# A change to a kernel

A Trainium2 kernel in Tile for eight cores. Each change is traced through the code before it is run; then its result is given, and at the end why.

## The inputs

From the reference program:

~~~python
D_MODEL = 1024
BATCH = 1
SEQ = 1024
DEPTH = 1
GRID_W = 64
CTX_LEN = 256
EPS = 1e-6
LRU_WIDTH = 1024
LRU_HEADS = 16
LRU_HEAD_DIM = LRU_WIDTH // LRU_HEADS
LRU_CONV = 4
LRU_C = 8.0
SSD_WIDTH = 1024
SSD_HEAD_DIM = 64
SSD_HEADS = SSD_WIDTH // SSD_HEAD_DIM
SSD_GROUPS = 2
SSD_STATE = 128
SSD_CONV = 4
SSD_CHUNK = 128
SSD_CONV_DIM = SSD_WIDTH + 2 * SSD_GROUPS * SSD_STATE
D_MIX = LRU_WIDTH + SSD_WIDTH
D_IN = 2 * LRU_WIDTH + SSD_WIDTH + SSD_CONV_DIM + 2 * SSD_HEADS
D_FF = 3 * D_MODEL
FFN_CONV = 3
kernel_name = "hybrid_rglru_ssd_convffn_prefix_ctx"
_first_inputs = setup_float32
_narrow_inputs = setup_float32
~~~

The reference program's inputs, by name, type and shape, before any split over the cores:

~~~text
x: bfloat16 [1, 1024, 1024]
c: bfloat16 [1, 1024]
ctx: bfloat16 [1, 256, 1024]
c_ctx: bfloat16 [1024]
ada_w: bfloat16 [1, 1024, 6144]
ada_b: bfloat16 [1, 6144]
norm1_g: bfloat16 [1, 1024]
w_in: bfloat16 [1, 1024, 4640]
lru_conv_w: bfloat16 [1, 4, 1024]
lru_conv_b: bfloat16 [1, 1024]
lru_wa: bfloat16 [1, 2, 16, 64, 64]
lru_ba: bfloat16 [1, 2, 1024]
lru_wx: bfloat16 [1, 2, 16, 64, 64]
lru_bx: bfloat16 [1, 2, 1024]
lru_lambda: bfloat16 [1, 2, 1024]
ssd_conv_w: bfloat16 [1, 4, 1536]
ssd_conv_b: bfloat16 [1, 1536]
ssd_a_log: bfloat16 [1, 2, 16]
ssd_dt_bias: bfloat16 [1, 2, 16]
ssd_d: bfloat16 [1, 16]
ssd_norm_g: bfloat16 [1, 1024]
w_out: bfloat16 [1, 2048, 1024]
norm2_g: bfloat16 [1, 1024]
ffn_w_up: bfloat16 [1, 1024, 6144]
ffn_conv_w: bfloat16 [1, 3, 6144]
ffn_conv_b: bfloat16 [1, 6144]
ffn_w_down: bfloat16 [1, 3072, 1024]
final_norm_g: bfloat16 [1024]
~~~

## The kernel

This version passes the check below.

~~~python
from contextlib import ExitStack
import concourse.bass as bass
import concourse.tile as tile
from concourse import mybir
BF = mybir.dt.bfloat16
F32 = mybir.dt.float32
AF = mybir.ActivationFunctionType
OP = mybir.AluOpType
ALL = ("core_a", "core_b", "hbm")
RG = [list(range(8))]
EPS = 1e-6
def input_shard_spec():
    return {
        "x": (None, ALL, None),
        "c": (None, ALL),
        "ctx": (None, ALL, None),
        "c_ctx": (ALL,),
        "ada_w": (None, ALL, None),
        "lru_conv_w": (None, None, ALL),
        "lru_conv_b": (None, ALL),
        "lru_wa": (None, None, ALL, None, None),
        "lru_ba": (None, None, ALL),
        "lru_wx": (None, None, ALL, None, None),
        "lru_bx": (None, None, ALL),
        "lru_lambda": (None, None, ALL),
        "ssd_a_log": (None, None, ALL),
        "ssd_dt_bias": (None, None, ALL),
        "ssd_d": (None, ALL),
    }
def kernel(tc, ins, outs):
    nc = tc.nc
    V, S, G, T, SP = nc.vector, nc.scalar, nc.gpsimd, nc.tensor, nc.sync
    out = outs[0]
    HALVES = ((0, 512), (512, 512))
    PARTS = ((0, 512), (512, 256), (768, 256))
    ORDERED = {mybir.EngineType.Activation, mybir.EngineType.DVE, mybir.EngineType.PE, mybir.EngineType.Pool}
    def gather(*moves, pattern="R p f -> S p R f", kind="repeat"):
        with tc.collective(replica_groups=RG, shared_outs=[m[0] for m in moves], sems=len(moves)) as cc:
            sems = list(cc.sems)
            incs = [cc.remote_dma_broadcast_einops(m[0], m[1], remote_sem=sem, **{kind: (m + (pattern,))[2]}) for m, sem in zip(moves, sems)]
            for m, sem, inc in zip(moves, sems, incs):
                cc.wait_inc(sem, inc, acquire=[m[0]])
    def exchange(dst, src):
        gather((dst, src), pattern="R p S f -> S p R f", kind="rearrange")
    with ExitStack() as es:
        P = es.enter_context(tc.sbuf_pool(name="p", bufs=1, side="left"))
        left, right, start = ExitStack(), ExitStack(), ExitStack()
        cnt = [0]
        def sb(shape, dt=BF, name=None, pool=None):
            cnt[0] += 1
            return (pool or P).tile(shape, dt, name=name or f"t{cnt[0]}")
        w_out = sb([128, 16, 1024], BF, "w_out")
        lruo = sb([128, 8, 128], BF, "lruo")
        ssdo = sb([128, 8, 128], BF, "ssdo")
        lrur = sb([128, 8, 128], BF, "lrur")
        ssdr = sb([128, 8, 128], BF, "ssdr")
        G1 = sb([128, 1024], BF, "G1")
        G2 = sb([128, 1024], BF, "G2")
        gfin = sb([128, 1024], BF, "gfin")
        x_sb = sb([128, 1024], BF, "x_sb")
        x1 = sb([128, 1024], F32, "x1")
        M = left.enter_context(tc.sbuf_pool(name="mix", bufs=1, side="left"))
        EP = right.enter_context(tc.sbuf_pool(name="early", bufs=1, side="right"))
        w_in = sb([128, 8, 580], BF, "w_in", EP)
        hl = [sb([128, 8, 64], BF, "hl0", EP), sb([128, 8, 96], BF, "hl1", EP)]
        ev = [sb([128, 8, 8, 64], BF, "ev0", EP), sb([128, 8, 8, 96], BF, "ev1", EP)]
        sa = start.enter_context(tc.sbuf_pool(name="sA", bufs=1, side="right"))
        bcd = es.enter_context(tc.tile_pool(name="dram", bufs=1, space=bass.MemoryType.DRAM)).tile([512, 1280], BF, name="bcd")
        es.enter_context(tc.manual_schedule(engines={mybir.EngineType.SP}))
        craw = sb([128, 2], BF, "craw")
        scr = sb([128, 8], F32, "scr")
        ada1 = sb([128, 2048], BF, "ada1", sa)
        ctx_sb = sb([32, 1024], BF, "ctx_sb", sa)
        rows1 = sb([56, 128], BF, "rows1")
        rows = sb([64, 128], BF, "rows")
        fcw = sb([4, 768], BF, "fcw")
        SP.dma_start(out=craw[:, 0:1], in_=ins["c"][0, :].unsqueeze(1))
        SP.dma_start(out=craw[:, 1:2], in_=ins["c_ctx"][:].unsqueeze(1))
        SP.dma_start(out=ada1[:], in_=ins["ada_w"][0, :, 0:2048])
        SP.dma_start(out=x_sb[:], in_=ins["x"][0])
        SP.dma_start(out=ctx_sb[:], in_=ins["ctx"][0, :, :])
        SP.dma_start(out=rows1[0:48, :], in_=ins["ada_b"][0, :].rearrange("(k p) -> k p", p=128))
        SP.dma_start(out=rows1[48:56, :], in_=ins["norm1_g"][0, :].rearrange("(k p) -> k p", p=128))
        pid = SP.partition_id()
        wv = ins["w_in"][0, :, :].rearrange("(k p) n -> p k n", p=128)
        BC, LU, XS, ZZ, LG = 0, 68, 196, 324, 452
        bco = 1024 + 256 * ((pid // 2) % 2) + 128 * (pid // 4) + 64 * (pid % 2)
        SP.dma_start(out=w_in[:, :, BC:BC + 64], in_=wv[:, :, bass.ds(bco + 3072, 64)])
        for i in range(2):
            SP.dma_start(out=w_in[:, :, 64 + 2 * i:66 + 2 * i], in_=wv[:, :, bass.ds(4608 + 16 * i + 2 * pid, 2)])
        V.memset(rows[:], 0.0)
        SP.dma_start(out=rows[0:4, :], in_=ins["lru_conv_w"][0, :, :])
        SP.dma_start(out=rows[4:5, :], in_=ins["lru_conv_b"][:, :])
        SP.dma_start(out=rows[5:7, :], in_=ins["lru_ba"][0, :, :])
        SP.dma_start(out=rows[7:9, :], in_=ins["lru_bx"][0, :, :])
        SP.dma_start(out=rows[9:11, :], in_=ins["lru_lambda"][0, :, :])
        SP.dma_start(out=rows[11:19, :], in_=ins["norm2_g"][0, :].rearrange("(k p) -> k p", p=128))
        SP.dma_start(out=rows[19:27, :], in_=ins["ssd_norm_g"][0, :].rearrange("(k p) -> k p", p=128))
        SP.dma_start(out=w_in[:, :, LU:LU + 128], in_=wv[:, :, bass.ds(128 * pid, 128)])
        SP.dma_start(out=rows[27:31, :], in_=ins["ssd_conv_w"][0, :, bass.ds(128 * pid, 128)])
        SP.dma_start(out=rows[31:32, :], in_=ins["ssd_conv_b"][:, bass.ds(128 * pid, 128)])
        SP.dma_start(out=rows[32:36, 0:64], in_=ins["ssd_conv_w"][0, :, bass.ds(bco, 64)])
        SP.dma_start(out=rows[36:37, 0:64], in_=ins["ssd_conv_b"][:, bass.ds(bco, 64)])
        smb = sb([128, 10], BF, "smb")
        SP.dma_start(out=smb[:, 0:4], in_=ins["ssd_a_log"][0].rearrange("d h -> (d h)").partition_broadcast(128))
        SP.dma_start(out=smb[:, 4:8], in_=ins["ssd_dt_bias"][0].rearrange("d h -> (d h)").partition_broadcast(128))
        SP.dma_start(out=smb[:, 8:10], in_=ins["ssd_d"][0].partition_broadcast(128))
        wblk = sb([128, 2, 2, 128], BF, "wblk")
        G.memset(wblk[:], 0.0)
        for h in range(2):
            for g, nm in enumerate(("lru_wa", "lru_wx")):
                SP.dma_start(out=wblk[64 * h:64 * h + 64, :, g, 64 * h:64 * h + 64], in_=ins[nm][0, :, h].rearrange("d i j -> i d j"))
        ident = sb([128, 128], BF, "ident")
        ones = sb([128, 128], BF, "ones")
        G.memset(ones[:], 1.0)
        def sel(o, op, sign=1):
            G.affine_select(out=o, in_=ones[:], compare_op=op, fill=0.0, base=0, pattern=[[-sign, 128]], channel_multiplier=sign)
        sel(ident[:], OP.is_equal)
        mk = sb([128, 2, 128], BF, "mk")
        sel(mk[:, 0, :], OP.is_ge, -1)
        sel(mk[:, 1, :], OP.is_ge)
        sl = sb([128, 2, 128], BF, "sl")
        sel(sl[:, 0, :], OP.is_gt)
        sel(sl[:, 1, :], OP.is_gt, -1)
        cols = sb([128, 64], F32, "cols")
        c1 = sb([128, 56], F32, "c1")
        A1 = sb([128, 8, 2], F32, "A1")
        A2 = sb([128, 8], F32, "A2")
        mod2 = sb([128, 32], F32, "mod2")
        cs = sb([128, 2], BF, "cs")
        dgs = sb([128, 8, 128], BF, "dgs")
        dgb = sb([64, 4, 64], BF, "dgb")
        kt = sb([128, 2], F32, "kt")
        kc = sb([128, 2], F32, "kc")
        kcn = sb([128, 2], F32, "kcn")
        aexp = sb([128, 4], F32, "aexp")
        dsk = sb([128, 1], F32, "dsk")
        back = sb([128, 1], F32, "back")
        SEL = sb([96, 32], BF, "SEL")
        NSEL = sb([96, 32], BF, "NSEL")
        NEG = sb([128, 2, 128], BF, "NEG")
        manual = ExitStack()
        manual.enter_context(tc.manual_schedule(engines=ORDERED))
        with tc.psum_pool(name="psA", bufs=1) as pa:
            V.memset(scr[:], 1.0)
            S.activation(scr[:, 1:2], scr[:, 0:1], AF.Silu)
            S.activation(cs[:], craw[:], AF.Silu)
            S.activation(scr[:, 2:3], scr[:, 0:1], AF.Sqrt)
            pm = pa.tile([128, 32], F32, name="pm")
            for i in range(16):
                T.matmul(pm[:, 2 * i:2 * i + 2], ada1[:, 128 * i:128 * i + 128], cs[:], start=True, stop=True)
            m1 = sa.tile([128, 32], F32, name="m1")
            V.tensor_copy(m1[:], pm[:])
            m1a = sa.tile([128, 8, 32], F32, name="m1a")
            gather((m1a[:], m1[:]))
            def rstd(src, n, nm):
                junk = sa.tile([n, 1024], BF, name="junk" + nm)
                ss = sa.tile([n, 1], F32, name="ss" + nm)
                S.activation(junk[:], src[:], AF.Square, accum_out=ss[:])
                V.tensor_scalar(ss[:], ss[:], 1.0 / 1024, EPS, OP.mult, OP.add)
                S.activation(ss[:], ss[:], AF.Sqrt)
                V.reciprocal(ss[:], ss[:])
                return ss
            ssl = rstd(x_sb, 128, "l")
            xn = sa.tile([128, 1024], BF, name="xnl")
            V.tensor_scalar(xn[:], x_sb[:], ssl[:], None, OP.mult)
            ssc = rstd(ctx_sb, 32, "c")
            pts = [pa.tile([128, 4, 128], BF, name=f"pt{i}") for i in range(2)]
            for k in range(8):
                T.transpose(pts[k % 2][:, k // 2, :], xn[:, 128 * k:128 * k + 128], ident[:])
            pr2 = pa.tile([128, 56], BF, name="pr2")
            T.transpose(pr2[:], rows1[:], ident[0:56, 0:56])
            V.tensor_copy(c1[:], pr2[:])
            m1s = sa.tile([128, 32], F32, name="m1s")
            V.tensor_reduce(m1s[:], m1a[:].rearrange("p r f -> p f r"), axis=mybir.AxisListType.X, op=OP.add)
            mod1 = sa.tile([128, 16, 2], F32, name="mod1")
            V.tensor_tensor(mod1[:], m1s[:].rearrange("p (k c) -> p k c", c=2), c1[:, 0:16].unsqueeze(2).to_broadcast([128, 16, 2]), OP.add)
            V.scalar_tensor_tensor(A1[:], mod1[:, 8:16, :], 1.0, c1[:, 48:56].unsqueeze(2).to_broadcast([128, 8, 2]), OP.add, OP.mult)
            wm = pa.tile([128, 512], F32, name="wm")
            for half in range(2):
                for k in range(8):
                    o, i_ = hl[half][:, k, 0:64], pts[k % 2][:, k // 2, 64 * half:64 * half + 64]
                    if k % 2 == 0:
                        S.activation(o, i_, AF.Identity, bias=mod1[:, k, 0:1], scale=A1[:, k, 0:1])
                    else:
                        V.tensor_scalar(o, i_, A1[:, k, 0:1], mod1[:, k, 0:1], OP.mult, OP.add)
                if half == 0:
                    cn = sa.tile([32, 1024], BF, name="xnc")
                    V.tensor_scalar(cn[:], ctx_sb[:], ssc[:], None, OP.mult)
                    pc = pa.tile([128, 8, 32], BF, name="pc")
                    for k in range(8):
                        T.transpose(pc[:, k, :], cn[:, 128 * k:128 * k + 128], ident[0:32, 0:32])
                    for i in range(6):
                        T.matmul(wm[:].rearrange("p (h d t) -> p h d t", h=2, d=2), hl[0][:, 0:2, :].rearrange("p k n -> p (k n)"),
                                 mk[:].unsqueeze(1).to_broadcast([128, 2, 2, 128]), start=True, stop=True)
            ct = sa.tile([128, 8, 32], F32, name="ct")
            V.tensor_tensor(ct[:], pc[:], A1[:, :, 1:2].to_broadcast([128, 8, 32]), OP.mult)
            V.tensor_tensor(hl[1][:, :, 64:96], ct[:], mod1[:, 0:8, 1:2].to_broadcast([128, 8, 32]), OP.add)
            gather((ev[0][:], hl[0][:]), (ev[1][:], hl[1][:]), pattern="R p k f -> S p R k f")
            G.tensor_copy(w_in[0:1, 0, XS:XS + 1], ev[1][0:1, 0, 0, 0:1])
            SP.dma_start(out=w_in[:, :, XS:XS + 128], in_=wv[:, :, bass.ds(3072 + 128 * pid, 128)])
            pr = pa.tile([128, 64], BF, name="pr")
            T.transpose(pr[:], rows[:], ident[0:64, 0:64])
            V.tensor_copy(cols[:], pr[:])
            for k in range(4):
                V.tensor_scalar(dgb[:, k, :], ident[0:64, 0:64], cols[0:64, 32 + k:33 + k], None, OP.mult)
            for t, base in enumerate((0, 27)):
                for k in range(4):
                    V.tensor_scalar(dgs[:, 4 * t + k, :], ident[:], cols[:, base + k:base + k + 1], None, OP.mult)
            for h in range(2):
                V.tensor_copy(dsk[64 * h:64 * h + 64, :], smb[64 * h:64 * h + 64, 8 + h:9 + h])
            V.tensor_tensor(SEL[:], ident[0:96, 0:32], ident[0:96, 32:64], OP.add)
            V.tensor_tensor(SEL[:], SEL[:], ident[0:96, 64:96], OP.add)
            V.tensor_scalar(NSEL[:], SEL[:], -1.0, None, OP.mult)
            V.tensor_scalar(NEG[:], mk[:], 1e30, -1e30, OP.mult, OP.add)
            S.activation(kt[:], cols[:, 9:11], AF.Softplus, scale=-1.0)
            V.tensor_scalar(kc[:], kt[:], -4.0, None, OP.mult)
            V.tensor_scalar(kcn[:], kt[:], 4.0, None, OP.mult)
            hb = sb([128, 4], F32, "hb")
            V.tensor_scalar(hb[:], cols[:, 5:9], 0.5, None, OP.mult)
            S.activation(aexp[:], smb[:, 0:4], AF.Exp)
            S.activation(scr[:, 3:4], scr[:, 0:1], AF.Silu)
        start.close()
        RB = right.enter_context(tc.sbuf_pool(name="rb", bufs=1, side="right", reuse_waits="tile"))
        ada2 = sb([128, 4096], BF, "ada2", RB)
        with tc.psum_pool(name="mm", bufs=6) as pmm, tc.psum_pool(name="sm", bufs=2) as psm:
            def proj(col, piece, m=128):
                ps = pmm.tile([128, 512], F32, name="mm")
                e, lo, n = ((ev[0], 0, 64), (ev[1], 0, 64), (ev[1], 64, 32))[piece]
                for k in range(8):
                    T.matmul(ps[0:m, 0:8 * n].rearrange("p (s c) -> p s c", c=n), w_in[:, k, col:col + m], e[:, :, k, lo:lo + n],
                             start=(k == 0), stop=(k == 7))
                return ps
            def uparts(m, tag):
                ul = M.tile([128, 1027], BF, name="ul" + tag)
                uc = M.tile([128, 259], BF, name="uc" + tag)
                for t_, e in ((ul, 1026), (uc, 258)):
                    G.memset(t_[:, 0:2], 0.0)
                    G.memset(t_[:, e:e + 1], 0.0)
                return ul, uc, m
            def fill(u, ps, piece, column):
                ul, uc, m = u
                if piece == 2:
                    V.tensor_copy(uc[0:m, 2:258], ps[0:m, 0:256])
                elif column:
                    V.tensor_copy(ul[0:m, 2:1026].rearrange("p (c s r) -> p s c r", s=8, r=2)[:, :, :, piece],
                                  ps[0:m, :].rearrange("p (s c) -> p s c", s=8))
                else:
                    V.tensor_copy(ul[0:m, 2:1026].rearrange("p (s r c) -> p s r c", s=8, r=2)[:, :, piece, :],
                                  ps[0:m, :].rearrange("p (s c) -> p s c", s=8))
            def conv(u, dg, m, sink):
                ul, uc, _ = u
                for (uu, o, n, oo) in ((ul, 0, 512, 0), (ul, 512, 512, 512), (uc, 0, 256, 1024)):
                    pv = pmm.tile([128, 512], F32, name="mm")
                    for k in range(4):
                        T.matmul(pv[0:m, 0:n], dg(k), uu[0:m, o + k:o + k + n], start=(k == 0), stop=(k == 3))
                    sink(oo, n, pv)
            uB, uL = uparts(68, "0"), uparts(128, "4")
            fill(uL, proj(LU, 0), 0, False)
            fill(uB, proj(BC, 0, 68), 0, True)
            fill(uL, proj(LU, 1), 1, False)
            fill(uL, proj(LU, 2), 2, False)
            fill(uB, proj(BC, 1, 68), 1, True)
            SP.dma_start(out=ada2[:], in_=ins["ada_w"][0, :, 2048:6144])
            for dst, o in [(ZZ, 2048 + 128 * pid), (LG, 1024 + 128 * pid)]:
                SP.dma_start(out=w_in[:, :, dst:dst + 128], in_=wv[:, :, bass.ds(o, 128)])
            SP.dma_start(out=gfin[:], in_=ins["final_norm_g"][:].partition_broadcast(128))
            def load_w_out(k):
                SP.dma_start(out=w_out[:, 2 * k:2 * k + 2, :], in_=ins["w_out"][0, 256 * k:256 * k + 256].rearrange("(k p) n -> p k n", p=128))
            load_w_out(0)
            load_w_out(1)
            xc3 = M.tile([128, 1536], BF, name="xc3")
            def lru_sink(o, n, pv):
                for dd in ([256 + o] if o < 1024 else [0, 1280]):
                    V.tensor_scalar(xc3[:, dd:dd + n], pv[:, 0:n], cols[:, 4:5], None, OP.add)
            def gate(d, g, t):
                for (o, n) in (((256, 512), (768, 512), (0, 256)) if d == 0 else ((0, 512), (512, 512), (1024, 256))):
                    ps = pmm.tile([128, 512], F32, name="mm")
                    T.matmul(ps[:, 0:n], wblk[:, d, g, :], xc3[:, 256 * d + o:256 * d + o + n], start=True, stop=True)
                    S.activation(t[:, o:o + n], ps[:, 0:n], AF.Tanh, bias=hb[:, 2 * g + d:2 * g + d + 1], scale=0.5)
            conv(uL, lambda k: dgs[:, k, :], 128, lru_sink)
            fill(uB, proj(BC, 2, 68), 2, True)
            ag, av, gi = [], [], []
            for d in range(2):
                r = M.tile([128, 1280], F32, name=f"r{d}")
                a = M.tile([128, 1280], F32, name=f"a{d}")
                gate(d, 0, r)
                ag.append(r)
                av.append(a)
            bcl = sb([64, 1280], BF, "bcl", RB)
            def bc_sink(o, n, pv):
                S.activation(bcl[:, o:o + n], pv[0:64, 0:n], AF.Silu, bias=cols[0:64, 36:37])
            conv(uB, lambda k: dgb[:, k, :], 64, bc_sink)
            pdt = psm.tile([128, 10, 4], BF, name="sm")
            for j in range(10):
                src = uB[0][64:68, 2 + 128 * j:130 + 128 * j] if j < 8 else uB[1][64:68, 128 * j - 1022:128 * j - 894]
                T.transpose(pdt[:, j, :], src, ident[64:68, 64:68])
            dt = M.tile([128, 10, 4], F32, name="dt")
            V.tensor_tensor(dt[:], pdt[:], smb[:, 4:8].unsqueeze(1).to_broadcast([128, 10, 4]), OP.add)
            pm2 = psm.tile([128, 32], F32, name="sm")
            for i in range(32):
                T.matmul(pm2[:, i:i + 1], ada2[:, 128 * i:128 * i + 128], cs[:, 0:1], start=True, stop=True)
            m2 = sb([128, 32], F32, "m2", RB)
            m2a = sb([128, 8, 32], F32, "m2a", RB)
            V.tensor_copy(m2[:], pm2[:])
            gather((bcd[:].rearrange("(r p) f -> r p f", r=8), bcl[:], "R p f -> S R p f"), (m2a[:], m2[:]))
            Bm = M.tile([128, 1280], BF, name="Bm")
            Cm = M.tile([128, 1280], BF, name="Cm")
            grp = pid // 4
            SP.dma_start(out=Bm[:], in_=bcd[bass.ds(256 * grp, 128), :])
            SP.dma_start(out=Cm[:], in_=bcd[bass.ds(256 * grp + 128, 128), :])
            for d in range(2):
                gi.append(M.tile([128, 1280], BF, name=f"gi{d}"))
            uX = uparts(128, "4")
            fill(uX, proj(XS, 0), 0, True)
            gate(0, 1, gi[0])
            fill(uX, proj(XS, 1), 1, True)
            gate(1, 1, gi[1])
            V.scalar_tensor_tensor(gi[0][:], gi[0][:], 1.0, xc3[:, 0:1280], OP.add, OP.mult)
            fill(uX, proj(XS, 2), 2, True)
            pz = [proj(ZZ, 0)]
            V.scalar_tensor_tensor(gi[1][:], gi[1][:], 1.0, xc3[:, 256:1536], OP.add, OP.mult)
            S.activation(dt[:], dt[:], AF.Softplus)
            da = M.tile([128, 10, 4], F32, name="da")
            V.scalar_tensor_tensor(da[:], dt[:], -1.0, aexp[:].unsqueeze(1).to_broadcast([128, 10, 4]), OP.mult, OP.mult)
            dah = M.tile([128, 3, 10, 4], BF, name="dah")
            V.tensor_copy(dah[:, 0], da[:])
            V.tensor_tensor(da[:], da[:], dah[:, 0], OP.subtract)
            V.tensor_copy(dah[:, 1], da[:])
            V.tensor_tensor(dah[:, 2], da[:], dah[:, 1], OP.subtract)
            dar = M.tile([128, 3, 3, 32], BF, name="dar")
            V.tensor_copy(dar[:], dah[:, :, 0:8, :].rearrange("p a j q -> p a (j q)").unsqueeze(2).to_broadcast([128, 3, 3, 32]))
            def decay(d):
                S.activation(av[d][:], ag[d][:], AF.Exp, scale=kc[:, d:d + 1], bias=kc[:, d:d + 1])
            def decay_tanh(d):
                S.activation(ag[d][:], ag[d][:], AF.Tanh, scale=kcn[:, d:d + 1], bias=kcn[:, d:d + 1])
            decay(0)
            decay(1)
            decay_tanh(0)
            pw = psm.tile([128, 3, 40], F32, name="sm")
            for i, l in enumerate((sl[:, 0, :], sl[:, 1, :], ones[:])):
                for part in range(3):
                    T.matmul(pw[:, i, :], l, dah[:, part].rearrange("p j q -> p (j q)"), start=(part == 0), stop=(part == 2))
            pcs = psm.tile([96, 2, 128], F32, name="sm")
            for part in range(3):
                T.matmul(pcs[:], dar[:, part].rearrange("p a j -> p (a j)"), mk[:], start=(part == 0), stop=(part == 2))
            E = M.tile([128, 2, 10, 4], F32, name="E")
            pwv = pw[:].rearrange("p i (j q) -> p i j q", q=4)
            V.tensor_copy(E[:, 1], pwv[:, 2])
            V.tensor_copy(E[:, 0, :, 0:2], pwv[:, 0, :, 0:2])
            V.tensor_copy(E[:, 0, :, 2:4], pwv[:, 1, :, 2:4])
            V.tensor_tensor(E[:, 0, 8, 0:2], E[:, 0, 8, 0:2], E[:, 1, 9, 0:2], OP.add)
            V.tensor_tensor(E[:, 0, 9, 2:4], E[:, 0, 9, 2:4], E[:, 1, 8, 2:4], OP.add)
            S.activation(E[:], E[:], AF.Exp)
            decay_tanh(1)
            BT = sb([128, 10, 128], BF, "BT", RB)
            for g0, gn in ((8, 2), (0, 4), (4, 4)):
                pb = psm.tile([128, 4, 128], BF, name="sm")
                for jj in range(gn):
                    T.transpose(pb[:, jj, :], Bm[:, 128 * (g0 + jj):128 * (g0 + jj) + 128], ident[:])
                V.tensor_copy(BT[:, g0:g0 + gn, :], pb[:, 0:gn, :])
            cd = E[:, 1]
            cdx = M.tile([128, 2, 2, 64, 8], F32, name="cdx")
            cds = M.tile([128, 2, 2, 8], F32, name="cds")
            G.memset(cds[:], 0.0)
            def chunk_decays():
                for h in range(2):
                    V.tensor_copy(cds[:, 0, h, 1:8], cd[:, 0:7, h])
                    V.tensor_copy(cds[:, 1, h, 0:7], cd[:, 1:8, 2 + h])
            CS = M.tile([96, 2, 128], BF, name="CS")
            cr = M.tile([96, 2, 128], F32, name="cr")
            cm = M.tile([96, 2, 128], BF, name="cm")
            def cs_split():
                V.tensor_copy(CS[:], pcs[:])
                V.tensor_tensor(cr[:], pcs[:], CS[:], OP.subtract)
                V.tensor_copy(cm[:], cr[:])
                V.tensor_copy(CS[32:64], cm[32:64])
                V.tensor_tensor(CS[64:96], cr[64:96], cm[64:96], OP.subtract)
            for d in range(2):
                a2 = M.tile([128, 1280], F32, name="a2")
                G.tensor_tensor(a2[:], av[d][:], av[d][:], OP.mult)
                V.scalar_tensor_tensor(ag[d][:], a2[:], 1.0, ag[d][:], OP.add, OP.mult)
                if d == 0:
                    cs_split()
                    chunk_decays()
            xs = M.tile([128, 1280], BF, name="xs")
            def x_sink(o, n, pv):
                S.activation(xs[:, o:o + n], pv[:, 0:n], AF.Silu, bias=cols[:, 31:32])
            conv(uX, lambda k: dgs[:, 4 + k, :], 128, x_sink)
            zs = M.tile([128, 1024], BF, name="zs")
            lg = M.tile([128, 1024], BF, name="lg")
            def gated(ps, dst, fn, piece):
                S.activation(dst[:].rearrange("p (s r c) -> p s r c", r=2, c=64)[:, :, piece, :], ps[:].rearrange("p (s c) -> p s c", s=8), fn)
            gated(pz[0], zs, AF.Silu, 0)
            gated(proj(ZZ, 1), zs, AF.Silu, 1)
            V.tensor_reduce(mod2[:], m2a[:].rearrange("p r f -> p f r"), axis=mybir.AxisListType.X, op=OP.add)
            V.tensor_tensor(mod2[:], mod2[:], c1[:, 16:48], OP.add)
            V.scalar_tensor_tensor(A2[:], mod2[:, 16:24], 1.0, cols[:, 11:19], OP.add, OP.mult)
            G.tensor_copy(cdx[:].rearrange("p d h e j -> p (d h) e j"), cds[:].rearrange("p d h j -> p (d h) j").unsqueeze(2).to_broadcast([128, 4, 64, 8]))
            pl = [proj(LG, 0)]
            xdt = M.tile([128, 10, 4, 64], BF, name="xdt")
            xw = M.tile([128, 10, 4, 64], BF, name="xw")
            for g0, gn in ((8, 2), (0, 4), (4, 4)):
                ptx = psm.tile([128, 4, 128], BF, name="sm")
                for jj in range(gn):
                    T.transpose(ptx[:, jj, :], xs[:, 128 * (g0 + jj):128 * (g0 + jj) + 128], ident[:])
                for d in range(2):
                    V.tensor_tensor(xdt[:, g0:g0 + gn, 2 * d:2 * d + 2, :], ptx[:, 0:gn, :].rearrange("p j (h q) -> p j h q", h=2),
                                    dt[:, g0:g0 + gn, 2 * d:2 * d + 2].unsqueeze(3).to_broadcast([128, gn, 2, 64]), OP.mult)
                G.tensor_tensor(xw[:, g0:g0 + gn].rearrange("p j q e -> p (j q) e"), xdt[:, g0:g0 + gn].rearrange("p j q e -> p (j q) e"),
                                E[:, 0, g0:g0 + gn].rearrange("p j q -> p (j q)").unsqueeze(2).to_broadcast([128, 4 * gn, 64]), OP.mult)
            pl.append(proj(LG, 1))
            sus = []
            for d in range(2):
                su = M.tile([128, 1280], BF, name=f"su{d}")
                S.activation(su[:], ag[d][:], AF.Sqrt, scale=0.25)
                sus.append(su)
            V.tensor_tensor(gi[0][:], sus[0][:], gi[0][:], OP.mult)
            V.tensor_tensor_scan(gi[0][:], av[0][:], gi[0][:], 0.0, OP.mult, OP.add)
            def scan_back(i):
                h = gi[1]
                if i == 0:
                    V.tensor_tensor(h[:], sus[1][:], h[:], OP.mult)
                lo, hi = (640, 1280) if i == 0 else (0, 640)
                V.tensor_tensor_scan(h[:, lo:hi][:, ::-1], av[1][:, lo:hi][:, ::-1], h[:, lo:hi][:, ::-1],
                                     0.0 if i == 0 else back[:], OP.mult, OP.add)
                if i == 0:
                    V.tensor_copy(back[:], h[:, 640:641])
            for piece in range(2):
                gated(pl[piece], lg, AF.Gelu_apprx_tanh, piece)
            G.tensor_copy(w_out[0:1, 4, 0:1], Cm[0:1, 0:1])
            for k in range(2, 8):
                load_w_out(k)
            cwv = ins["ffn_conv_w"][0].rearrange("k (v n) -> k v n", v=2)
            cbv = ins["ffn_conv_b"][:, :].rearrange("o (v n) -> o v n", v=2)
            SP.dma_start(out=fcw[0:3, :].rearrange("k (v n) -> k v n", v=2), in_=cwv[:, :, bass.ds(384 * pid, 384)])
            SP.dma_start(out=fcw[3:4, :].rearrange("k (v n) -> k v n", v=2), in_=cbv[:, :, bass.ds(384 * pid, 384)])
            Hb = [[None, None], [None, None]]
            for d in range(2):
                for h in range(2):
                    st_ = pmm.tile([128, 64, 8], F32, name="mm")
                    q = 2 * d + h
                    for j in range(8):
                        c = j - 1 if d == 0 else j + 1
                        if 0 <= c < 8:
                            T.matmul(st_[:, :, j], BT[:, c, :], xw[:, c, q, :], start=True, stop=True)
                        else:
                            for i in range(2):
                                T.matmul(st_[:, :, j], BT[:, 8 + i, :], xw[:, 8 + i, q, :], start=(i == 0), stop=(i == 1))
                    H = M.tile([128, 64, 8], BF, name=f"H{q}")
                    fl_ = [t_.rearrange("p e j -> p (e j)") for t_ in (H[:], cdx[:, d, h], st_[:])]
                    if d == 1:
                        fl_ = [t_[:, ::-1] for t_ in fl_]
                    V.tensor_tensor_scan(fl_[0], fl_[1], fl_[2], 0.0, OP.mult, OP.add)
                    Hb[d][h] = H
            sc = M.tile([128, 8, 128], BF, name="sc")
            for g in range(2):
                psc = psm.tile([128, 4, 128], F32, name="sm")
                for jj in range(4):
                    jc = slice(512 * g + 128 * jj, 512 * g + 128 * jj + 128)
                    T.matmul(psc[:, jj, :], Bm[:, jc], Cm[:, jc], start=True, stop=True)
                V.tensor_copy(sc[:, 4 * g:4 * g + 4, :], psc[:])
            gates = []
            for gi_, (Gt, o) in enumerate([(G1, 0), (G2, 24)]):
                for hh in range(2):
                    dg = sb([128, 4, 128], BF, f"dg{gi_}{hh}", RB)
                    k = o + 4 * hh
                    G.tensor_tensor(dg[:], ident[:].unsqueeze(1).to_broadcast([128, 4, 128]), mod2[:, k:k + 4].unsqueeze(2).to_broadcast([128, 4, 128]), OP.mult)
                    gates.append((Gt[:, 512 * hh:512 * hh + 512], dg))
            def end_lru():
                ysum = gi[0][:, 256:1280]
                V.tensor_tensor(ysum, ysum, gi[1][:, 0:1024], OP.add)
                V.tensor_tensor(lruo[:].rearrange("p j t -> p (j t)"), ysum, lg[:], OP.mult)
                exchange(lrur[:], lruo[:])
        MD = left.enter_context(tc.sbuf_pool(name="mixd", bufs=3, side="left"))
        lps = ExitStack()
        plp = lps.enter_context(tc.psum_pool(name="lp", bufs=2, reuse_waits="tile"))
        with tc.psum_pool(name="seg", bufs=4, reuse_waits="tile") as pseg, \
                tc.psum_pool(name="py", bufs=2, reuse_waits="tile") as ppy:
            def row_sums(j, last):
                sg = pseg.tile([128, 512], F32, name="sg")
                for q in range(4):
                    T.matmul(sg[:, 128 * q:128 * q + 128], SEL[:, 4 * j + q:4 * j + q + 1].to_broadcast([96, 128]), CS[:, q // 2, :],
                             start=(q == 0), stop=(last and q == 3))
                return sg
            def rows_of_sums(j):
                sg = row_sums(j, True)
                X1 = MD.tile([128, 4, 128], BF, name="X1")
                S.activation(X1[:], sg[:].rearrange("p (q t) -> p q t", q=4), AF.Exp)
                CE = MD.tile([128, 4, 128], BF, name="CE")
                G.tensor_tensor(CE[:], X1[:], Cm[:, 128 * j:128 * j + 128].unsqueeze(1).to_broadcast([128, 4, 128]), OP.mult)
                return CE
            def differences(j):
                sg = row_sums(j, False)
                T.matmul(sg[:].rearrange("p (d h t) -> p d h t", d=2, h=2), ident[:], NEG[:].unsqueeze(2).to_broadcast([128, 2, 2, 128]), start=False, stop=False)
                for d in range(2):
                    T.matmul(sg[:, 256 * d:256 * d + 256], CS[:, d, :], NSEL[:, 4 * j + 2 * d:4 * j + 2 * d + 2].unsqueeze(2).to_broadcast([96, 2, 128]),
                             start=False, stop=(d == 1))
                X0 = MD.tile([128, 4, 128], BF, name="X0")
                S.activation(X0[:], sg[:].rearrange("p (q t) -> p q t", q=4), AF.Exp)
                Mt = MD.tile([128, 4, 128], BF, name="Mt")
                V.tensor_tensor(Mt[:], X0[:], sc[:, j, :].unsqueeze(1).to_broadcast([128, 4, 128]), OP.mult)
                return Mt
            def outputs(j, py, CE, Mt):
                for h in range(2):
                    o = py[64 * h:64 * h + 64, 128 * (j % 4):128 * (j % 4) + 128]
                    for d in range(2):
                        T.matmul(o, Hb[d][h][:, :, j], CE[:, 2 * d + h, :], start=(d == 0), stop=False)
                    for d in range(2):
                        T.matmul(o, xdt[:, j, 2 * d + h, :], Mt[:, 2 * d + h, :], start=False, stop=(d == 1))
            def lru_half(h):
                hs_ = slice(512 * h, 512 * h + 512)
                ps = plp.tile([128, 512], F32, name="lp")
                for k in range(8):
                    T.matmul(ps[:], lrur[:, k, :], w_out[:, k, hs_], start=(k == 0), stop=(k == 7))
                V.tensor_tensor(x1[:, hs_], ps[:], G1[:, hs_], OP.mult)
                V.tensor_tensor(x1[:, hs_], x1[:, hs_], x_sb[:, hs_], OP.add)
            py = None
            CEs, Mts = {0: rows_of_sums(0)}, {}
            CEs[1] = rows_of_sums(1)
            Mts[0] = differences(0)
            for j in range(8):
                if j < 6:
                    CEs[j + 2] = rows_of_sums(j + 2)
                if j < 7:
                    Mts[j + 1] = differences(j + 1)
                if j < 2:
                    scan_back(j)
                if 2 <= j < 6:
                    go, dg = gates[j - 2]
                    pg = plp.tile([128, 512], F32, name="lp")
                    T.matmul(pg[:], ones[:], dg[:].rearrange("p k n -> p (k n)"), start=True, stop=True)
                    S.activation(go, pg[:], AF.Identity)
                V.tensor_scalar(w_out[:, 8 + j, :], w_out[:, 8 + j, :], cols[:, 19 + j:20 + j], None, OP.mult)
                if j == 2:
                    end_lru()
                if j % 4 == 0:
                    py = ppy.tile([128, 512], F32, name="py")
                outputs(j, py, CEs[j], Mts[j])
                if j % 4 == 3:
                    j4 = j // 4
                    yt = M.tile([128, 512], BF, name="yt")
                    V.scalar_tensor_tensor(yt[:], xs[:, 512 * j4:512 * j4 + 512], dsk[:], py[:], OP.mult, OP.add)
                    V.tensor_tensor(ssdo[:].rearrange("p s (r c) -> p c s r", c=64)[:, 32 * j4:32 * j4 + 32],
                                    yt[:].rearrange("p (c s r) -> p c s r", s=8, r=2),
                                    zs[:].rearrange("p (s r c) -> p c s r", r=2, c=64)[:, 32 * j4:32 * j4 + 32], OP.mult)
            exchange(ssdr[:], ssdo[:])
            lru_half(0)
            lru_half(1)
        manual.close()
        left.close()
        right.close()
        LP = es.enter_context(tc.sbuf_pool(name="late", bufs=1, side="right", reuse_waits="tile"))
        w_up = sb([128, 8, 768], BF, "w_up", LP)
        w_dn = [sb([128, 8, 1024], BF, f"w_dn{i}", LP) for i in range(3)]
        upv = ins["ffn_w_up"][0].rearrange("(k p) n -> p k n", p=128)
        dnv = ins["ffn_w_down"][0].rearrange("(r i p) n -> i p r n", p=128, i=3)
        G.tensor_copy(w_up[0:1, 0, 384:385], ssdr[0:1, 0, 0:1])
        for v in (1, 0):
            SP.dma_start(out=w_up[:, :, 384 * v:384 * v + 384], in_=upv[:, :, bass.ds(3072 * v + 384 * pid, 384)])
        def load_w_dn(i):
            for hh in range(4):
                SP.dma_start(out=w_dn[i][:, 2 * hh:2 * hh + 2, :], in_=dnv[i][:, 2 * hh:2 * hh + 2, :])
        FP = es.enter_context(tc.sbuf_pool(name="ffn", bufs=1, side="left", reuse_waits="tile"))
        fl = [sb([128, 4, 128], BF, f"fl{i}", FP) for i in range(2)]
        fv = [sb([128, 8, 4, 128], BF, f"fv{i}", FP) for i in range(2)]
        fcol = sb([128, 6, 4], F32, "fcol", FP)
        with tc.psum_pool(name="po", bufs=2) as po, tc.psum_pool(name="po1", bufs=1) as po1, tc.sbuf_pool(name="so", bufs=1, side="left") as so:
            pf_ = po1.tile([128, 6, 4], BF, name="pf")
            for i in range(6):
                T.transpose(pf_[:, i, :], fcw[:, 128 * i:128 * i + 128], ident[0:4, 0:4])
            V.tensor_copy(fcol[:], pf_[:])
            sq = so.tile([128, 8, 128], BF, name="sq")
            S.activation(sq[:], ssdr[:], AF.Square)
            pn = po1.tile([128, 1], F32, name="pn")
            for k in range(8):
                T.matmul(pn[:], sq[:, k, :], ones[:, 0:1], start=(k == 0), stop=(k == 7))
            rs = so.tile([128, 1], F32, name="rs")
            V.tensor_scalar(rs[:], pn[:], 1.0 / 1024, EPS, OP.mult, OP.add)
            S.activation(rs[:], rs[:], AF.Sqrt)
            V.reciprocal(rs[:], rs[:])
            ss2 = so.tile([128, 3], F32, name="ss2")
            for i, (lo, n) in enumerate(PARTS):
                hs_ = slice(lo, lo + n)
                ps = po.tile([128, 512], F32, name="op")
                for k in range(8):
                    T.matmul(ps[:, 0:n], ssdr[:, k, :], w_out[:, 8 + k, hs_], start=(k == 0), stop=(k == 7))
                tm = so.tile([128, n], F32, name=f"tm{i}")
                V.scalar_tensor_tensor(tm[:], ps[:, 0:n], rs[:], G1[:, hs_], OP.mult, OP.mult)
                V.tensor_tensor(x1[:, hs_], x1[:, hs_], tm[:], OP.add)
                jk = so.tile([128, n], BF, name=f"jk{i}")
                S.activation(jk[:], x1[:, hs_], AF.Square, accum_out=ss2[:, i:i + 1])
            r2 = so.tile([128, 1], F32, name="r2")
            V.tensor_reduce(r2[:], ss2[:], axis=mybir.AxisListType.X, op=OP.add)
            V.tensor_scalar(r2[:], r2[:], 1.0 / 1024, EPS, OP.mult, OP.add)
            S.activation(r2[:], r2[:], AF.Sqrt)
            V.reciprocal(r2[:], r2[:])
            xn2 = so.tile([128, 1024], BF, name="xn2")
            ptf = [po1.tile([128, 4, 128], BF, name=f"ptf{i}") for i in range(2)]
            for half in range(2):
                hs_ = slice(512 * half, 512 * half + 512)
                V.tensor_scalar(xn2[:, hs_], x1[:, hs_], r2[:], None, OP.mult)
                for kk in range(4):
                    T.transpose(ptf[kk % 2][:, 2 * half + kk // 2, :], xn2[:, 512 * half + 128 * kk:512 * half + 128 * kk + 128], ident[:])
                for kk in range(4):
                    k = 4 * half + kk
                    if k % 2 == 0:
                        S.activation(fl[half][:, kk, :], ptf[0][:, 2 * half + kk // 2, :], AF.Identity, bias=mod2[:, 8 + k:9 + k], scale=A2[:, k:k + 1])
                    else:
                        V.tensor_scalar(fl[half][:, kk, :], ptf[1][:, 2 * half + kk // 2, :], A2[:, k:k + 1], mod2[:, 8 + k:9 + k], OP.mult, OP.add)
            gather((fv[0][:], fl[0][:]), (fv[1][:], fl[1][:]), pattern="R p k f -> S p R k f")
            S.activation(scr[:, 4:5], fl[1][:, 2, 0:1], AF.Gelu_apprx_tanh)
        G.tensor_copy(w_dn[0][0:1, 0, 0:1], fv[1][0:1, 0, 0, 0:1])
        for i in range(3):
            load_w_dn(i)
        lps.close()
        ao = sb([128, 3, 8, 128], BF, "ao", FP)
        ar = [sb([128, 8, 128], BF, f"ar{i}", FP) for i in range(3)]
        with tc.psum_pool(name="pu", bufs=3) as pu, tc.psum_pool(name="pd", bufs=1) as pd, tc.sbuf_pool(name="sf", bufs=2, side="left") as sf, \
                tc.sbuf_pool(name="sf1", bufs=1, side="left") as sf1:
            pdn = pd.tile([128, 1024], F32, name="pd")
            def down(i):
                for lo, n in HALVES:
                    for R in range(8):
                        T.matmul(pdn[:, lo:lo + n], ar[i][:, R, :], w_dn[i][:, R, lo:lo + n], start=(i == 0 and R == 0), stop=(i == 2 and R == 7))
            for i in range(3):
                cv_ = [None, None]
                for v in (1, 0):
                    pp = pu.tile([128, 2, 512], F32, name="pu")
                    for k in range(8):
                        for h in range(2):
                            T.matmul(pp[:, h, :].rearrange("p (s t) -> p s t", t=128), w_up[:, k, 384 * v + 128 * i:384 * v + 128 * i + 128],
                                     fv[k // 4][:, 4 * h:4 * h + 4, k % 4, :], start=(k == 0), stop=(k == 7))
                    pf = pp[:].rearrange("p h n -> p (h n)")
                    cw = lambda k: fcol[:, 3 * v + i, k:k + 1]
                    t = sf.tile([128, 1024], F32, name=f"cv{v}")
                    S.activation(t[:], pf, AF.Identity, bias=cw(3), scale=cw(1))
                    V.scalar_tensor_tensor(t[:, 1:1024], pf[:, 0:1023], cw(0), t[:, 1:1024], OP.mult, OP.add)
                    V.scalar_tensor_tensor(t[:, 0:1023], pf[:, 1:1024], cw(2), t[:, 0:1023], OP.mult, OP.add)
                    cv_[v] = t
                    if v == 1:
                        gt = sf.tile([128, 1024], F32, name="gt")
                        S.activation(gt[:], t[:], AF.Gelu_apprx_tanh)
                V.tensor_tensor(ao[:, i].rearrange("p j t -> p (j t)"), gt[:], cv_[0][:], OP.mult)
                exchange(ar[i][:], ao[:, i])
                if i == 2:
                    S.activation(scr[:, 5:6], gt[:, 0:1], AF.Square)
                    S.activation(scr[:, 6:7], scr[:, 5:6], AF.Sqrt)
                if i > 0:
                    down(i - 1)
            down(2)
            ss3 = sf1.tile([128, 2], F32, name="ss3")
            x2 = sf1.tile([128, 1024], F32, name="x2")
            for i, (lo, n) in enumerate(HALVES):
                hs_ = slice(lo, lo + n)
                V.tensor_tensor(x2[:, hs_], pdn[:, hs_], G2[:, hs_], OP.mult)
                V.tensor_tensor(x2[:, hs_], x2[:, hs_], x1[:, hs_], OP.add)
                jk = sf1.tile([128, n], BF, name=f"jf{i}")
                S.activation(jk[:], x2[:, hs_], AF.Square, accum_out=ss3[:, i:i + 1])
            r3 = sf1.tile([128, 1], F32, name="r3")
            V.tensor_reduce(r3[:], ss3[:], axis=mybir.AxisListType.X, op=OP.add)
            V.tensor_scalar(r3[:], r3[:], 1.0 / 1024, EPS, OP.mult, OP.add)
            S.activation(r3[:], r3[:], AF.Sqrt)
            V.reciprocal(r3[:], r3[:])
            ov = out[0, :, :].rearrange("(j p) d -> p j d", p=128)
            moves = []
            for q in range(4):
                hs_ = slice(256 * q, 256 * q + 256)
                o = sf1.tile([128, 256], BF, name=f"o{q}")
                V.scalar_tensor_tensor(o[:], x2[:, hs_], r3[:], gfin[:, hs_], OP.mult, OP.mult)
                oa = sf1.tile([128, 8, 256], BF, name=f"oa{q}")
                moves.append((oa[:], o[:]))
            gather(*moves)
            for q in range(4):
                SP.dma_start(out=ov[:, :, 256 * q:256 * q + 256], in_=moves[q][0])
~~~

## The check

Each version is built for the chip and then run in the instruction-level simulator with its race detector on. The run must end, and the outputs must be finite and agree with the reference within bounds. A version can fail by a data race, a semaphore race, a deadlock, NaN or inf, wrong values, a read of memory that it has not written, or a refusal by the build. The simulator fills memory that was never written with NaN and refuses most reads of bytes that still belong to an earlier tile. Tile gives a tile its slot at its first write; tiles of one tag take their slots in the order in which the code first writes them, while other ready work may be reordered; a deadlock over slots is found when the kernel is built.

## Change 1, to the kernel above

~~~diff
--- before.py
+++ after.py
@@ -616,13 +616,13 @@
         lps.close()
         ao = sb([128, 3, 8, 128], BF, "ao", FP)
         ar = [sb([128, 8, 128], BF, f"ar{i}", FP) for i in range(3)]
-        with tc.psum_pool(name="pu", bufs=3) as pu, tc.psum_pool(name="pd", bufs=1) as pd, tc.sbuf_pool(name="sf", bufs=2, side="left") as sf, \
+        with tc.psum_pool(name="pu", bufs=2) as pu, tc.psum_pool(name="pd", bufs=1) as pd, tc.sbuf_pool(name="sf", bufs=2, side="left") as sf, \
                 tc.sbuf_pool(name="sf1", bufs=1, side="left") as sf1:
-            pdn = pd.tile([128, 1024], F32, name="pd")
+            pdn = [pd.tile([128, 512], F32, name=f"pd{i}") for i in range(3)]
             def down(i):
-                for lo, n in HALVES:
+                for ps, (lo, n) in zip(pdn, PARTS):
                     for R in range(8):
-                        T.matmul(pdn[:, lo:lo + n], ar[i][:, R, :], w_dn[i][:, R, lo:lo + n], start=(i == 0 and R == 0), stop=(i == 2 and R == 7))
+                        T.matmul(ps[:, 0:n], ar[i][:, R, :], w_dn[i][:, R, lo:lo + n], start=(i == 0 and R == 0), stop=(i == 2 and R == 7))
             for i in range(3):
                 cv_ = [None, None]
                 for v in (1, 0):
@@ -649,27 +649,34 @@
                 if i > 0:
                     down(i - 1)
             down(2)
-            ss3 = sf1.tile([128, 2], F32, name="ss3")
+            ss3 = sf1.tile([128, 3], F32, name="ss3")
             x2 = sf1.tile([128, 1024], F32, name="x2")
-            for i, (lo, n) in enumerate(HALVES):
+            og, oa, os_ = [], [], []
+            for i, (lo, n) in enumerate(PARTS):
                 hs_ = slice(lo, lo + n)
-                V.tensor_tensor(x2[:, hs_], pdn[:, hs_], G2[:, hs_], OP.mult)
+                V.tensor_tensor(x2[:, hs_], pdn[i][:, 0:n], G2[:, hs_], OP.mult)
                 V.tensor_tensor(x2[:, hs_], x2[:, hs_], x1[:, hs_], OP.add)
+                o = sf1.tile([128, n], BF, name=f"o{i}")
+                (G if i else V).tensor_tensor(o[:], x2[:, hs_], gfin[:, hs_], OP.mult)
+                og.append(o)
+                oa.append(sf1.tile([128, 8, n], BF, name=f"oa{i}"))
+                os_.append(sf1.tile([128, 8, n], BF, name=f"os{i}"))
                 jk = sf1.tile([128, n], BF, name=f"jf{i}")
                 S.activation(jk[:], x2[:, hs_], AF.Square, accum_out=ss3[:, i:i + 1])
             r3 = sf1.tile([128, 1], F32, name="r3")
+            r3a = sf1.tile([128, 8, 1], F32, name="r3a")
             V.tensor_reduce(r3[:], ss3[:], axis=mybir.AxisListType.X, op=OP.add)
             V.tensor_scalar(r3[:], r3[:], 1.0 / 1024, EPS, OP.mult, OP.add)
             S.activation(r3[:], r3[:], AF.Sqrt)
             V.reciprocal(r3[:], r3[:])
             ov = out[0, :, :].rearrange("(j p) d -> p j d", p=128)
-            moves = []
-            for q in range(4):
-                hs_ = slice(256 * q, 256 * q + 256)
-                o = sf1.tile([128, 256], BF, name=f"o{q}")
-                V.scalar_tensor_tensor(o[:], x2[:, hs_], r3[:], gfin[:, hs_], OP.mult, OP.mult)
-                oa = sf1.tile([128, 8, 256], BF, name=f"oa{q}")
-                moves.append((oa[:], o[:]))
-            gather(*moves)
-            for q in range(4):
-                SP.dma_start(out=ov[:, :, 256 * q:256 * q + 256], in_=moves[q][0])
+            gather((oa[0][:], og[0][:]), (oa[1][:], og[1][:]), (r3a[:], r3[:]), (oa[2][:], og[2][:]))
+            for i, (lo, n) in enumerate(PARTS):
+                for h in range(0, n, 256):
+                    for j in range(8):
+                        o_, i_ = os_[i][:, j, h:h + 256], oa[i][:, j, h:h + 256]
+                        if j < 5:
+                            V.tensor_scalar(o_, i_, r3a[:, j, :], None, OP.mult)
+                        else:
+                            S.activation(o_, i_, AF.Identity, scale=r3a[:, j, :])
+                    SP.dma_start(out=ov[:, :, lo + h:lo + h + 256], in_=os_[i][:, :, h:h + 256])
~~~

### Trace

1. The diff, in order.
   - Pool `pu` goes from `bufs=3` to `bufs=2`.
   - The one tile `pdn` [128,1024] F32 becomes three tiles `pd0`..`pd2`, each [128,512] F32. `down` walks `PARTS` (512, 256, 256) and writes `ps[:, 0:n]`.
   - `ss3` becomes [128,3]. The residual loop walks `PARTS`, reading `pdn[i][:, 0:n]`.
   - Tiles `o{i}` now hold `x2 * gfin` in BF16, on Vector for i=0 and GpSimd for i=1,2. `oa{i}` and a new `os{i}` are [128,8,n] BF16.
   - `r3a` [128,8,1] F32 is new. The last `gather` carries four moves: oa0, oa1, r3a, oa2.
   - Scaling by `r3a[:, j, :]` moves to the receiver: Vector for j<5, Scalar for j=5..7, into `os_`. Four stores read `os_`.

2. PSUM space. One `pu` tile is 2·512·4 = 4096 bytes, or two banks; two buffers take four banks. `pd0`..`pd2` have distinct names and take one bank each. The sum is 7 of 8, against 6 + 2 = 8 before. `po` and `po1` left with their `with`, and `plp` left at `lps.close()`. The space fits.

3. Can two buffers of `pu` deadlock? Six tiles are written in the order (i=0,v=1), (0,0), (1,1), (1,0), (2,1), (2,0). The third needs the first's slot, whose readers are `S.activation(t[:], pf, ...)` and two `scalar_tensor_tensor`. They need `fcol`, the matmuls and a `cv{v}` slot. For i=2,v=1, the `cv1` slot is that of i=0, read by its taps and by the Gelu that fills `gt`. None of those readers needs a later `pu` tile, so the slots come free.

4. Accumulation bits. For part 1, i=0, R=0 issues `start=True` into `pd1`'s own bank; 22 matmuls add; i=2, R=7 closes. Part 2 starts in another bank. The Trainium skill's PSUM page says that a first matmul clears the bits of its whole bank, and here no second group lives in that bank. Columns 256..511 of `pd1` and `pd2` stay unwritten, and the reads stop at n=256.

5. Residual loop, i=0: columns 0..511 of `x2` are `pd0 * G2 + x1`, then `o0 = x2 * gfin` on Vector. At i=1 columns 512..767 feed `o1` on GpSimd. At i=2 it is 768..1023. GpSimd sees only `x2`, `gfin` and `o`, all in SBUF, so its lack of a PSUM port does not matter. The three `accum_out` columns of `ss3` are all filled before `tensor_reduce`.

6. Is the scale right for each row? `r3` is one value per token row of the sending core. `gather` uses "R p f -> S p R f", so `r3a[:, j, 0]` is core j's factor and `oa[i][:, j, :]` core j's rows. The product `oa * r3a` is (x2·gfin)·r3, the old value with one additional BF16 rounding. That rounding is small.

7. Are the received tiles read early? The loop in `gather` has `cc.wait_inc(sem, inc, acquire=[m[0]])` for every move, with `sems=len(moves)` = 4. The scale reads follow the acquisitions of `oa` and `r3a`. Each move keeps its own semaphore, and the count of four is the old one.

8. Stores. Part 0 has h=0 and 256; parts 1 and 2 have h=0. For i=0, h=256, all j=0..7 write `os0[:, j, 256:512]`, and the store goes to output columns 256..511. The last trip covers 768..1023. All 1024 columns are written once, and the store depends on both writing engines through tracked tiles. A `[128,1]` F32 pointer scalar is legal on both engines.

9. SBUF space is the remaining place, as `os` adds 8·(512+256+256)·2 = 16384 bytes. Pools open in the tail are `p`, `late`, `ffn`, `sf` and `sf1`. Small tiles are rounded to 32 bytes.
   - `p`: w_out 32768; lruo, ssdo, lrur, ssdr 8192; G1, G2, gfin, x_sb 8192; x1 4096. That is 53248.
   - `p`, the rest: craw, scr 64; rows1, rows 512; fcw 1536; smb 32; wblk 1024; ident, ones 512; mk, sl 1024; cols 256; c1 224; A1 64; A2 32; mod2 128; cs 32; dgs 2048; dgb 512; kt, kc, kcn 96; aexp, dsk, back 96; SEL, NSEL 128; NEG 512; hb 32. That is 8864, so `p` is 62112.
   - `late`: w_up 12288 and three w_dn of 16384, 61440.
   - `ffn`: fl 2048, fv 16384, fcol 96, ao 6144, ar 6144, 30816.
   - `sf`: cv0, cv1 and gt, 4096 each, twice: 24576.
   - `sf1`: x2 4096, o 2048, oa 16384, os 16384, jf 2048, ss3, r3, r3a 96: 41056.
   - Sum: 62112 + 61440 + 30816 + 24576 + 41056 = 220000 bytes.

10. The limit. The SBUF page of the Trainium skill gives 224 KiB active less 16 KiB of DMA descriptor scratch, about 208 KiB usable, or 212992 bytes. The sum is 7008 bytes above. The old `sf1` was 24640, for a total of 203584, which fits.

11. Does the passing code contradict that limit elsewhere? At the mix phase:
    - left: `p` 62112, `mix` 85184, `mixd` 4·3·1024 = 12288;
    - right: `early` 32320 and `rb` 18560.
    
    The total is 210464, below 212992 by 2528, so the limit stands uncontradicted. The names `ul4` and `uc4`, shared by two calls of `uparts`, save 2624 bytes there, without which the limit would be passed.

12. Could `os` take over other bytes? Each `os{i}` has its own name and so its own slot at `bufs=1`. `sf` stays open beside `sf1` in the same `with`, and `late` and `ffn` stay open in `es`. Nothing shares the 16384 bytes.

13. Weighing. The PSUM split, the accumulation groups, the gather of `r3a` and the receiver-side scaling all hold. The tail's SBUF demand exceeds the usable space by about 7 KB on every schedule, so the build is expected to refuse the kernel for lack of space. The remaining doubt is whether the build reserves the full 16 KiB scratch; against the bare 224 KiB the sum would fit.

Verdict before the run: the build refuses it (chance of passing: 25 in 100).

### Result

The version was refused by the build.

~~~text
ValueError: Not enough space for pool "sf1" with 40.09375 kb per partition, max_allocated=0 in MemoryType.SB. There was 33.09375 kb per partition left
Pool allocated at kernel.py:711
~~~

## Trying a fix

Steps 9, 10 and 12 found it: 41056 bytes are the message's 40.09375 kb for "sf1", against 33.09375 left, 7168 bytes short. A repair must free those; scaling inside `oa` drops the 16384 of `os` and keeps the receiver-side scale.

~~~diff
--- before.py
+++ after.py
@@ -652,5 +652,5 @@
             ss3 = sf1.tile([128, 3], F32, name="ss3")
             x2 = sf1.tile([128, 1024], F32, name="x2")
-            og, oa, os_ = [], [], []
+            og, oa = [], []
             for i, (lo, n) in enumerate(PARTS):
                 hs_ = slice(lo, lo + n)
@@ -661,5 +661,4 @@
                 og.append(o)
                 oa.append(sf1.tile([128, 8, n], BF, name=f"oa{i}"))
-                os_.append(sf1.tile([128, 8, n], BF, name=f"os{i}"))
                 jk = sf1.tile([128, n], BF, name=f"jf{i}")
                 S.activation(jk[:], x2[:, hs_], AF.Square, accum_out=ss3[:, i:i + 1])
@@ -675,8 +674,8 @@
                 for h in range(0, n, 256):
                     for j in range(8):
-                        o_, i_ = os_[i][:, j, h:h + 256], oa[i][:, j, h:h + 256]
+                        o_ = i_ = oa[i][:, j, h:h + 256]
                         if j < 5:
                             V.tensor_scalar(o_, i_, r3a[:, j, :], None, OP.mult)
                         else:
                             S.activation(o_, i_, AF.Identity, scale=r3a[:, j, :])
-                    SP.dma_start(out=ov[:, :, lo + h:lo + h + 256], in_=os_[i][:, :, h:h + 256])
+                    SP.dma_start(out=ov[:, :, lo + h:lo + h + 256], in_=oa[i][:, :, h:h + 256])
~~~

The pool falls to 24672 bytes, 24.09375 kb, and leaves 9 kb of the 33.09375. Input and output of each scale now coincide exactly, and each slice is scaled once. `acquire` holds local writes of `oa` until all pushes have landed, and no later send writes it. The remaining risks are the one-element gather of `r3a`, the additional BF16 rounding and a fault that the space error hid; none looks likely. Chance of passing: 88 in 100.

The patched version passed the check.

The run confirms the build accepts the pool and the check passes; the patched version was not run on a chip. The patch cures the fault for the check. It gives up only the separate copy `os`, so each scale overwrites what was received; the three parts, the gather of `r3a` and the scaling at the receiver stay. No other place needs mending.

## Why change 1 failed

The message gives the deciding rule: a pool must fit in what the pools still open leave of a partition. The SBUF page of the Trainium skill gives the scale, about 208 KiB usable. In `sf1`, with `bufs=1`, every name has its own bytes. Before the change the stores read the received `oa` tiles directly, with no second set, and `sf1` needed 24640 bytes.

On a chip. The build refuses this version, so no program exists and nothing reaches a chip.

The trace in hindsight. The verdict was right, by the real cause. Step 9 decided it: its sum for `sf1` holds to the byte. Step 10 subtracts rightly from the 212992 bytes that it takes as the limit and gets 7008; the build itself came out 7168 short. The four other pools recount to 178944, and 33888 bytes left puts the ceiling at 212832, 160 bytes under the 212992 used; no printed tile accounts for those 160. Steps 11 and 12 recount correctly (210464 at the mix phase). The result settles the doubt of step 13: the build does not offer the bare 224 KiB. The patched version shows that nothing else in the change fails the check once `sf1` fits.

To carry over. When a change adds a tile name or a buffer to an SBUF pool, add up in bytes every SBUF pool open at the same time and compare with the usable space, about 208 KiB and here 160 bytes less, not with the full 224 KiB.
